# A change to a kernel

A Trainium2 kernel in Tile. Each change is traced through the code before it is run; then its result is given, and at the end why.

## The inputs

From the reference program:

~~~python
D_MODEL = 1024
BATCH = 1
SEQ = 1024
DEPTH = 1
HEAD_DIM = 64
N_ATTN_HEADS = 8
N_DELTA_HEADS = 8
ATTN_WIDTH = N_ATTN_HEADS * HEAD_DIM
DELTA_WIDTH = N_DELTA_HEADS * HEAD_DIM
MIX_WIDTH = ATTN_WIDTH + DELTA_WIDTH
DILATED_BRANCHES = ((128, 1), (512, 4), (2048, 16))
PAD_UNIT = 2048
N_BUCKETS = 32
MAX_DISTANCE = 2048
CONV_WIDTH = 4
CHUNK = 64
D_FF = (8 * D_MODEL + 3 * 256 - 1) // (3 * 256) * 256
IN_WIDTH = 3 * ATTN_WIDTH + 4 * DELTA_WIDTH + 2 * N_DELTA_HEADS
EPS = 1e-6
NEG_INF = -1e30
kernel_name = 'hybrid_dilated_attn_gated_deltanet_block'
_drawn_inputs = setup_inputs
def setup_inputs(seed: int = 0) -> dict:
    key = jax.random.key(seed)
    ks = jax.random.split(key, 20)
    f32 = jnp.float32
    def nrm(k, shape, scale):
        return jax.random.normal(k, shape, f32) * scale
    dt = jnp.exp(jax.random.uniform(ks[9], (DEPTH, N_DELTA_HEADS), f32,
                                    minval=math.log(1e-3), maxval=math.log(1e-1)))
    return {
        'x': nrm(ks[0], (BATCH, SEQ, D_MODEL), 1.0),
        'c': nrm(ks[1], (BATCH, D_MODEL), 1.0),
        'w_ada': nrm(ks[2], (DEPTH, D_MODEL, 6 * D_MODEL), 0.5 * D_MODEL ** -0.5),
        'b_ada': nrm(ks[3], (DEPTH, 6 * D_MODEL), 0.02),
        'norm_attn_g': 1.0 + nrm(ks[4], (DEPTH, D_MODEL), 0.05),
        'w_in': nrm(ks[5], (DEPTH, D_MODEL, IN_WIDTH), D_MODEL ** -0.5),
        'rel_bias': nrm(ks[6], (N_BUCKETS, N_ATTN_HEADS), 0.5),
        'conv_w': nrm(ks[7], (DEPTH, CONV_WIDTH, 3 * DELTA_WIDTH), CONV_WIDTH ** -0.5),
        'a_log': jnp.log(jax.random.uniform(ks[8], (DEPTH, N_DELTA_HEADS), f32, minval=1.0, maxval=16.0)),
        'dt_bias': dt + jnp.log(-jnp.expm1(-dt)),
        'delta_norm_g': 1.0 + nrm(ks[10], (DEPTH, HEAD_DIM), 0.05),
        'w_out': nrm(ks[11], (DEPTH, MIX_WIDTH, D_MODEL), MIX_WIDTH ** -0.5),
        'norm_ffn_g': 1.0 + nrm(ks[12], (DEPTH, D_MODEL), 0.05),
        'w_gate': nrm(ks[13], (DEPTH, D_MODEL, D_FF), D_MODEL ** -0.5),
        'w_up': nrm(ks[14], (DEPTH, D_MODEL, D_FF), D_MODEL ** -0.5),
        'w_down': nrm(ks[15], (DEPTH, D_FF, D_MODEL), D_FF ** -0.5),
        'final_norm_g': 1.0 + nrm(ks[16], (D_MODEL,), 0.05),
    }
def setup_inputs(seed=0):
    import zlib
    import numpy as np
    out = dict(_drawn_inputs(seed))
    spreads = {}
    factors = {'b_ada': 2.762,
     'norm_attn_g': 4.117,
     'rel_bias': 3.551,
     'delta_norm_g': 7.742,
     'norm_ffn_g': 4.118}
    for name, (base, spread) in spreads.items():
        noise = np.random.default_rng([zlib.crc32(name.encode()), seed]).standard_normal(out[name].shape)
        drawn = base * np.exp(spread * noise) if base else spread * noise
        out[name] = __import__('jax').numpy.asarray(drawn.astype(out[name].dtype))
    for name, factor in factors.items():
        out[name] = (out[name] * factor).astype(out[name].dtype)
    return out
~~~

## The kernel

This version passes the check below. Parts that the changes do not touch are left out, as marked.

~~~python
import math
from contextlib import ExitStack, contextmanager
import numpy as np
import concourse.bass as bass
import concourse.tile as tile
from concourse import mybir
from concourse.masks import make_identity
F32 = mybir.dt.float32
F32R = mybir.dt.float32r
AF = mybir.ActivationFunctionType
ALU = mybir.AluOpType
AX = mybir.AxisListType
PSUM = bass.MemoryType.PSUM
DRAM = bass.MemoryType.DRAM
P = 128
T = 1024
D = 1024
KT = D // P
TB = T // P
HALF = 512
FT = 22
NF = FT // 2
SKEW = 4
TCB = 3
MODS = 1.9
BURST = 4
EARLY = 1
LEVELS = ("z0", 4), ("z1", 24)
TAIL = 4
FRONT = 4 * 20.48 + 14 * 10.24
AHEADF = 3
XB, ETB, AT, AV = 5, 6, 1, 3
EPS = 1e-6
BIG = 1e30
WSLOT = 512
FILL = {
# ... lines 37 to 73 left out
def build(tc, I, out):
# ... lines 75 to 77 left out
    def pool(name, side="left", bufs=1, space=None):
        st = ExitStack()
        kw = {} if space is None else {"space": space}
        p = st.enter_context(
            tc.tile_pool(name=name, bufs=bufs, side=side, reuse_waits="tile", **kw)
        )
        return p, st
    ends = op(tc.tile_pool(name="ends", bufs=1, side="right"))
    ends.tile([P, 56], F32, name="end", tag="end")
    cp = op(tc.tile_pool(name="cp", bufs=1))
    dr = op(tc.tile_pool(name="dr", bufs=1, space=DRAM))
    def const(shape, name, dt=F32):
        return cp.tile(shape, dt, name=name, tag=name)
    def urgent():
        return tc.high_priority(offset=6000)
    ident = const([P, P], "ident")
# ... lines 94 to 107 left out
    def small(name, shape, src):
        t = const(shape, name)
        nc.sync.dma_start(t, src)
        return t
# ... lines 112 to 117 left out
    hh = [ph.tile([P, T], F32R, name=f"hh{k}", tag=f"hh{k}") for k in range(KT)]
    hl = [ph.tile([P, T], F32R, name=f"hl{k}", tag=f"hl{k}") for k in range(KT)]
    pg, spg = pool("pg", space=PSUM)
    def psb(name, tag, bufs):
        return pg.tile([P, HALF], F32, name=name, tag=tag, bufs=bufs)
    def gbank(name):
        return psb(name, "g", 2)
    def sbank(name):
        return psb(name, "s", 2)
    def tbank(name):
        return psb(name, "t", 2)
    def abank(name):
        return psb(name, "a", 1)
    def ybank(name):
        return psb(name, "y", 1)
    def start(name, tag, shape=None, dt=F32):
        n = {"xp": 2, "qk": 4, "lu": 5, "o": 2, "VN": 2, "R": 1, "tc": TCB, "yt": 1, "os": 1, "zl": 1}.get(tag, 2)
        return (pr if tag in ("dt", "xp") else pd).tile(shape or [P, T], dt, name=name, tag=tag, bufs=n)
# ... lines 136 to 146 left out
    for t, cs in zip(tbl, (slice(0, T), slice(T, T + P))):
# ... lines 148 to 150 left out
    mod = const([P, 48], "mod")
    G1 = const([P, KT], "G1")
    G2 = const([P, KT], "G2")
    R_d = dr.tile([8, 1152], F32, name="R_d")
    Rb_d = dr.tile([8, P, 1152], F32, name="Rb_d")
# ... lines 156 to 158 left out
        ps = tbank(f"ps_R{j}")
# ... lines 160 to 167 left out
    nc.vector.memset(sh1, 0.0)
    def rows4(ps, win, w, nt, last, first=False):
        v = w.rearrange("p (t j m) -> p j t m", j=4, m=32)
        for j in range(4):
            nc.tensor.matmul(
                ps[32 * j : 32 * j + 32, 0 : 32 * nt], win, v[:, j], start=first, stop=last, skip_group_check=True
            )
    def by_columns(ps, out, nt, add=None, shape=None, tag="os"):
        t = shape or start("turned", tag, [P, 256])
        nc.vector.transpose(t[:, 0 : 32 * nt], ps[:, 0 : 32 * nt])
        if add is None:
            nc.vector.tensor_copy(out, t[:, 0 : 32 * nt : 32])
        else:
            nc.vector.tensor_tensor(out=out, in0=t[:, 0 : 32 * nt : 32], in1=add, op=ALU.add)
    def wsplit(src, n, name, eng=None, hurry=True):
        raw = wp.tile([P, slot], F32, name=f"wr_{name}", tag="wr", bufs=3)
        hi = wp.tile([P, slot], F32R, name=f"wh_{name}", tag="wh", bufs=5)
        lo = wp.tile([P, slot], F32R, name=f"wl_{name}", tag="wl", bufs=5)
        with urgent() if hurry else ExitStack():
            nc.sync.dma_start(raw[:, :n], src)
            nc.scalar.copy(hi[:, :n], raw[:, :n])
            (eng or nc.gpsimd).tensor_tensor(
                out=lo[:, :n], in0=raw[:, :n], in1=hi[:, :n].bitcast(F32), op=ALU.subtract
            )
        return hi, lo
    first = [b(f"f{j}") for j, b in enumerate([gbank] * 2 + [sbank] * 2 + [tbank] * 2)]
# ... lines 194 to 199 left out
    def first_mm(bank, k):
        hf, j = bank // 4, bank % 4
        cs, w0 = slice(hf * HALF, (hf + 1) * HALF), slice(j * P, (j + 1) * P)
        for n_, (a, b) in enumerate(((ws[k][0], hh), (ws[k][1], hh), (ws[k][0], hl))):
            nc.tensor.matmul(
                first[bank], a[:, w0], b[k][:, cs], start=(k == 0 and n_ == 0), stop=(k == KT - 1 and n_ == 2)
            )
    wf = [start(f"wf{j}", ("dt", "xp")[j // 2], [P, 2, HALF]) for j in range(3)]
    wf = [wf[k // 2][:, k % 2] for k in range(5)]
    wf += [wp.tile([P, WSLOT], F32, name=f"wf{k}", tag="wr", bufs=3)[:, 0:HALF] for k in range(5, 8)]
    xts = [start(f"xt{k}", "lu" if k < 5 else ("vb" if k < 7 else "kd")) for k in range(KT)]
    def x_load(k):
        nc.sync.dma_start(xts[k], I["xT"][k * P : (k + 1) * P])
    def w_load(k):
        nc.sync.dma_start(wf[k], I["wfirst"][k])
    groups = ((9, 3), (12, 4), (0, 4), (4, 4))
    wms = {}
    def mod_load(g):
        t0, nt = groups[g]
        for i in range(4):
            w = start(f"wm{g}_{i}", "qk", [P, 2, 128 * nt])
            nc.sync.dma_start(
                w, I["wada"][256 * i : 256 * i + 256, P * t0 : P * (t0 + nt)].rearrange("(k p) n -> p k n", p=P)
            )
            wms[g, i] = w
    def mod_sum(g):
        t0, nt = groups[g]
        ps = pmod[g]
# ... lines 228 to 240 left out
    def scaled(k, n):
        nc.vector.tensor_tensor(
            out=wbg[:, k : k + n], in0=wba[:, k : k + n],
            in1=G1[:, k : k + n].unsqueeze(2).to_broadcast([P, n, 32]), op=ALU.mult,
        )
    def square(k):
        sq = sqs[k % 2]
        nc.scalar.activation(sq, xts[k], AF.Square)
        for j in range(4):
            nc.tensor.matmul(
                psq[32 * j : 32 * j + 32], ones[:, 0:32], sq[:, 256 * j : 256 * j + 256], start=False,
                stop=(k == KT - 1), skip_group_check=True,
            )
            nc.tensor.matmul(
                pba[32 * j : 32 * j + 32], wbg[:, k], xts[k][:, 256 * j : 256 * j + 256], start=False,
                stop=(k == KT - 1), skip_group_check=True,
            )
    V0 = 16
    vraw = [start(f"vraw{i}", ("kd", "kt")[i], [P, 2, HALF]) for i in range(2)]
    def v_load(s):
        for j in range(2):
            loads[0] = nc.sync.dma_start(vraw[s][:, j], I["wd"][V0 + j, s])
# ... lines 263 to 282 left out
    for k in range(KT):
        wr = wf[k]
        hi = wp.tile([P, WSLOT], F32R, name=f"wh_f{k}", tag="wh", bufs=5)
        lo = wp.tile([P, WSLOT], F32R, name=f"wl_f{k}", tag="wl", bufs=5)
# ... lines 287 to 298 left out
        for hf in range(2):
# ... lines 300 to 316 left out
    def v_slab(s, j):
        raw_ = vraw[s][:, j]
        hi = wp.tile([P, slot], F32R, name=f"wh_vd{j}_{s}", tag="wh", bufs=5)
        lo = wp.tile([P, slot], F32R, name=f"wl_vd{j}_{s}", tag="wl", bufs=5)
        n = slice(0, HALF)
        with urgent():
            nc.scalar.copy(hi[:, n], raw_[:, n])
            nc.gpsimd.tensor_tensor(out=lo[:, n], in0=raw_[:, n], in1=hi[:, n].bitcast(F32), op=ALU.subtract)
        vs[s, j] = hi, lo
    def first_end(bank):
        for k in range(KT - 3, KT):
            first_mm(bank, k)
# ... lines 329 to 336 left out
    def rs_out(i):
        nc.vector.memset(psq, 0.0)
        nc.tensor.matmul(
            psq, ones[32 * i : 32 * i + 1, :], rr[32 * i : 32 * i + 1, :], start=False, stop=True, skip_group_check=True
        )
        nc.scalar.copy(rs[:, 256 * i : 256 * i + 256], psq)
    for i, bank in enumerate((2, 3, 0, 1)):
# ... lines 344 to 367 left out
        ps = aux[:, P * i : P * i + P]
# ... lines 369 to 377 left out
    def first_out(bank):
        hf = bank // 4
        cs = slice(hf * HALF, (hf + 1) * HALF)
        nc.vector.tensor_tensor(out=xps[bank % 4][:, cs], in0=first[bank], in1=rs[:, cs], op=ALU.mult)
    def normed(k, hf):
        cs = slice(hf * HALF, (hf + 1) * HALF)
        if k % 3 < 2 or hf == 0:
            nc.vector.scalar_tensor_tensor(
                out=xts[k][:, cs], in0=xts[k][:, cs], scalar=G1[:, k : k + 1], in1=rs[:, cs], op0=ALU.mult, op1=ALU.mult
            )
        else:
            nc.gpsimd.tensor_tensor(out=xts[k][:, cs], in0=xts[k][:, cs], in1=rs[:, cs], op=ALU.mult)
    def split(k, hf):
        xt, cs = xts[k], slice(hf * HALF, (hf + 1) * HALF)
# ... lines 392 to 403 left out
    vxp = {j: pr.tile([P, T], F32, name=f"xp_v{j}", tag="xp", bufs=2) for j in range(2)}
    for bank in (2, 3, 0, 1):
        first_out(bank)
    fbv = const([P, 2], "fbv")
    for hf in range(2):
        cs = slice(hf * HALF, (hf + 1) * HALF)
# ... lines 410 to 415 left out
        def step(k, js):
            w0 = slice((k % 4) * P, (k % 4 + 1) * P)
            for j in js:
                wh, wl = vs[k // 4, j]
                for n_, (a, b) in enumerate(((wh, hh), (wh, hl), (wl, hh))):
                    nc.tensor.matmul(
                        banks[j], a[:, w0], b[k][:, cs], start=(k == 0 and n_ == 0), stop=(k == KT - 1 and n_ == 2)
                    )
# ... lines 424 to 437 left out
        cs = slice(0, T if j < 2 else HALF)
# ... lines 439 to 444 left out
    def scratch(name, n, shape):
        return [dr.tile(shape, F32, name=f"{name}{i}_d") for i in range(n)]
    class _:
# ... lines 448 to 450 left out
        G = dr.tile([64, P], F32, name="G_d")
# ... lines 452 to 458 left out
        R = Rb_d
        x2 = scratch("x2", 2, [4, P, D])
        xp = scratch("xp", 2 * KT, [P, HALF])
        g2 = dr.tile([KT, P], F32, name="g2_d")
        ao = [scratch(f"ao{i}_", NF, [P, HALF]) for i in range(7)]
        wt = [scratch(f"wt{i}_", NF, [P, HALF]) for i in range(4)]
    def conv(ci, xp, dst):
        nc.scalar.activation(dst, xp, AF.Copy, scale=cw[:, ci, 3:4])
        for s_ in range(1, 4):
            nc.vector.scalar_tensor_tensor(
                out=dst[:, s_:T], in0=xp[:, 0 : T - s_], scalar=cw[:, ci, 3 - s_ : 4 - s_], in1=dst[:, s_:T],
                op0=ALU.mult, op1=ALU.add,
            )
        nc.scalar.activation(dst, dst, AF.Silu)
    kd, qd = {}, {}
    last, taken = [None], [None]
    fill = [None]
    used = [0.0]
    def ahead(us):
        some = us > 0
        while us > 0:
            w = next(fill[0], None)
            if w is None:
                break
            us -= w
            used[0] += w
        return some and last[0] is not None
    @contextmanager
    def turn(name):
        with tc.issue_after(last[0].ins) if ahead(FILL.get(name, 0)) else ExitStack():
            yield
    def gemm(ps, slabs, mh, ml, cs):
        n = len(slabs) * 4 * 3
        i = 0
        for (wh, wl), k0 in slabs:
            for k4 in range(4):
                w0 = slice(k4 * P, (k4 + 1) * P)
                for a, b in ((wh, mh), (wh, ml), (wl, mh)):
                    last[0] = nc.tensor.matmul(ps, a[:, w0], b[k0 + k4][:, cs], start=(i == 0), stop=(i == n - 1))
                    i += 1
                yield 0.64
    def proj_d(col, name, evac):
        slabs = [(wsplit(I["wd"][col, s], 512, f"{name}_{s}"), 4 * s) for s in range(2)]
        for hf in range(2):
            ps = gbank(f"g_{name}_{hf}")
            yield from gemm(ps, slabs, hh, hl, slice(hf * HALF, (hf + 1) * HALF))
            evac(hf, ps)
    def proj_t(src, n, name, evac, slabs=()):
        slabs = list(slabs) + [
            wsplit(src[s], 2 * n, f"{name}_{s}", nc.vector if (name, s) == ("z1", 3) else None)
            for s in range(len(slabs), 4)
        ]
        for tb in range(TB):
# ... lines 512 to 521 left out
            evac(tb, ps)
    def run(gen):
        for _w in gen:
            pass
    for q in range(2):
        ps = gbank(f"g_qd{q}")
        cs = slice(HALF, T)
# ... lines 529 to 531 left out
    def z_evac(g):
        def f(tb, ps):
            zt = pv.tile([P, 256], F32, name=f"zt{g}_{tb}", tag="ev", bufs=4)
            with urgent():
                taken[0] = nc.scalar.activation(zt, ps[:, 0:256], AF.Silu)
            with held():
                nc.sync.dma_start(_.zg[TB * g + tb], zt)
        return f
    def c64(name):
        return const([P, 64], name)
# ... lines 542 to 546 left out
    def per_head(v):
        return v.rearrange("p (g h) -> p g h", g=2).unsqueeze(2).to_broadcast([P, 2, 8, 4])
    def v4(t):
        return t.rearrange("p (g n h) -> p g n h", g=2, n=8)
# ... lines 551 to 560 left out
    def decays():
# ... lines 562 to 567 left out
        ps = tbank("ps_G")
        nc.tensor.matmul(ps[:, 0:64], tri, t2, start=True, stop=True)
        nc.scalar.mul(Gc, ps[:, 0:64], -1.0)
        ps = tbank("ps_Gl")
# ... lines 572 to 576 left out
        ps = tbank("ps_GT")
        nc.tensor.transpose(ps[:64, 0:P], Gc, ident)
        GT = pd.tile([64, P], F32, name="GT", tag="nbpT", bufs=1)
# ... lines 580 to 582 left out
    S = [[const([P, P], f"S{q}_{i}") for i in range(3)] for q in range(2)]
# ... lines 584 to 586 left out
    def bc(v, n):
        return v.unsqueeze(len(v.shape)).to_broadcast(list(v.shape) + [n])
    sel = {}
    def delta_rows(g):
        dts = []
        for hl_ in range(4):
            dt_ = pd.tile([P, 8, P], F32, name=f"dt{g}_{hl_}", tag="lu", bufs=5)
# ... lines 594 to 606 left out
    def delta_norms(g):
        n = {}
        for name in ("rk", "eq", "nbp", "nbg", "kds", "lr"):
            n[name] = pd.tile([P, 8, 4], F32, name=f"{name}{g}", tag=name, bufs=2)
        return n
    def delta_turn(g, kind, q, src, norms=None, keep=False):
        hp = 2 * g + q
        if keep:
            ktt = pd.tile([P, 8, P], F32, name=f"kt{hp}", tag="kt", bufs=2)
        for hf in range(2):
# ... lines 617 to 623 left out
            if norms:
                sq = pd.tile([P, HALF], F32, name=f"sq{kind}{hp}_{hf}", tag="tm", bufs=1)
# ... lines 626 to 634 left out
    def delta_prep(g, st, norms, kt, lts):
        rk, eq, nbp, nbg, kds, lr = (norms[k] for k in ("rk", "eq", "nbp", "nbg", "kds", "lr"))
        gs = slice(32 * g, 32 * g + 32)
        def g3(t):
            return t[:, gs].rearrange("p (n h) -> p n h", n=8)
# ... lines 640 to 656 left out
        ps = tbank(f"ps_bp{g}")
        nc.tensor.transpose(ps[:32, 0:P], nbp.rearrange("p n h -> p (n h)"), ident)
        nbpT = pd.tile([32, P], F32, name=f"nbpT{g}", tag="nbpT", bufs=1)
# ... lines 660 to 662 left out
        for q in range(2):
            hp = 2 * g + q
            two = [pd.tile([P, 8, P], F32, name=f"qk{g}_{2 * q + e}", tag="qk", bufs=4) for e in range(2)]
# ... lines 666 to 695 left out
        for q in range(2):
# ... lines 697 to 703 left out
            eb = pr.tile([P, 8, P], F32, name=f"eb{hp}", tag="dt", bufs=2)
# ... lines 705 to 718 left out
    def held():
        return tc.issue_after(gate[0].ins) if gate[0] else ExitStack()
    def delta_rows_in(g, st):
        nt = pr.tile([P, 32, 32], F32, name=f"nt{g}", tag="dt", bufs=2)
        rows = nc.sync.dma_start(nt.rearrange("p j i -> p (j i)"), _.lt[g])
        bpr = pd.tile([P, 32], F32, name=f"bpr{g}", tag="nbpT", bufs=1)
        nc.sync.dma_start(
            bpr, bass.AP(tensor=_.bp[g].tensor, offset=_.bp[g][0:1, :].offset, ap=[[32, P], [1, 32]])
        )
        st["nt"] = nt, bpr
        return rows
    def delta_v(g, st, vps, rows):
        st["vb"] = []
        for q in range(2):
            hp = 2 * g + q
            vd = pd.tile([P, T], F32, name=f"vd{hp}", tag="lu", bufs=5)
# ... lines 735 to 737 left out
            vb = pd.tile([P, 8, P], F32, name=f"vb{hp}", tag="vb", bufs=2)
# ... lines 739 to 752 left out
    def delta_inverse(g, st):
# ... lines 754 to 757 left out
        tt = pr.tile([P, 32, 32], F32, name=f"tt{g}", tag="dt", bufs=2)
# ... lines 759 to 761 left out
        for j in range(31):
            m = 31 - j
            tmp = pd.tile([P, 256], F32, name=f"tm{g}_{j}", tag="tm", bufs=1)
# ... lines 765 to 773 left out
        tn = pr.tile([P, 32, 32], F32, name=f"tn{g}", tag="dt", bufs=2)
# ... lines 775 to 779 left out
        def head(hl_):
# ... lines 781 to 783 left out
            U = pd.tile([P, 8, P], F32, name=f"U{g}_{hl_}", tag="lu", bufs=5)
            st["U"].append(U)
            tc_ = pd.tile([P, 8, 64], F32, name=f"tc_{g}_{hl_}", tag="tc", bufs=TCB)
            t64, c2 = tc_[0:64], tc_[64:128]
            cs = pd.tile([P, 8, 32], F32, name=f"cs{g}_{hl_}", tag="cs", bufs=2)
# ... lines 789 to 837 left out
        for step in range(3 * SKEW + 8):
            for h in heads:
                next(h, None)
            if step % SKEW == 0 and step // SKEW < 4:
                if step == 0:
                    hold(*LEVELS[g])
                    front, evicted, quiet[0] = last[0].ins, taken[0], True
                heads.append(head(step // SKEW))
                with tc.issue_after(front):
                    next(heads[-1])
        quiet[0] = False
    def delta_scan(g, st):
        def state(n):
# ... lines 851 to 854 left out
            VN = pd.tile([P, 4, 64], F32, name=f"VN{g}_{n}", tag="VN", bufs=2)
            R = pd.tile([P, 4, 64], F32, name=f"R{g}_{n}", tag="R", bufs=1) if n > 0 else None
# ... lines 857 to 900 left out
        def readout(n, VN, So):
            tk = slice(n * P, (n + 1) * P)
            ps = (abank if g == 0 else sbank)(f"o{g}_{n}")
            with turn(f"so{g}_{n}"):
                for q in range(2):
                    if n > 0:
                        nc.tensor.matmul(
                            ps[:, q * P : (q + 1) * P], qd[2 * g + q][:, tk], So[q], start=True, stop=False,
                            skip_group_check=True,
                        )
                    for e in range(2):
                        h = 2 * q + e
                        nc.tensor.matmul(
                            ps[:, 64 * h : 64 * h + 64], st["qks"][h][:, n, :], VN[:, h, :], start=(n == 0),
                            stop=True, skip_group_check=True,
                        )
            o = pd.tile([P, 4, 64], F32, name=f"o{g}_{n}", tag="o", bufs=2)
            nc.scalar.copy(o.rearrange("p h d -> p (h d)"), ps[:, 0:256])
            zt = pd.tile([P, 256], F32, name=f"zl{g}_{n}", tag="zl", bufs=1)
            nc.sync.dma_start(zt, _.zg[TB * g + n])
            sq = pd.tile([P, 4, 64], F32, name=f"os{g}_{n}", tag="os", bufs=1)
            nc.gpsimd.tensor_tensor(out=sq, in0=o, in1=o, op=ALU.mult)
            f = pd.tile([P, 4], F32, name=f"of{g}_{n}", tag="of", bufs=2)
# ... lines 924 to 933 left out
        def flip(n, o):
            tk = slice(n * P, (n + 1) * P)
            ps = sbank(f"yt{g}_{n}")
            with turn(f"sy{g}_{n}"):
                for q in range(2):
                    nc.tensor.transpose(
                        ps[:, q * P : (q + 1) * P], o[:, 2 * q : 2 * q + 2, :].rearrange("p h d -> p (h d)"), ident
                    )
            yt = pd.tile([P, 2, P], F32, name=f"yt{g}_{n}", tag="yt", bufs=1)
            nc.scalar.copy(yt.rearrange("p q t -> p (q t)"), ps[:, 0:256])
            nc.sync.dma_start(_.yd[g][:, :, tk].rearrange("q p t -> p q t"), yt)
# ... lines 945 to 952 left out
    QA, KA, QD, KD, VD = 0, 4, 8, 12, 16
    def va_evac(c):
        def f(tb, ps):
            t = pv.tile([P, 256], F32, name=f"va{c}_{tb}", tag="ev", bufs=4)
            with urgent():
                taken[0] = nc.scalar.copy(t, ps[:, 0:256])
            with held():
                nc.sync.dma_start(_.va[c][:, :, tb].rearrange("i p d -> p i d"), t.rearrange("p (i d) -> p i d", i=2))
        return f
    def spill(name, dst):
        def f(hf, ps):
            for i in range(2):
                t = pv.tile([P, 256], F32, name=f"sp_{name}_{hf}_{i}", tag="ev", bufs=4)
                with urgent():
                    taken[0] = nc.scalar.copy(t, ps[:, 256 * i : 256 * i + 256])
                with held():
                    nc.sync.dma_start(dst[:, HALF * hf + 256 * i : HALF * hf + 256 * i + 256], t)
        return f
    def va_end(c):
        f = va_evac(c)
        def g(tb, ps):
            f(tb, ps)
            if c == 0:
                nc.sync.dma_start(Rb_d[tb], R_d[tb : tb + 1, :].to_broadcast([P, 1152]))
        return g
    def modulation():
        pm = ybank("mods")
        def load(i, k0):
            ws_ = []
            for k in range(k0, k0 + BURST, 2):
                w = pr.tile([P, 2, HALF], F32, name=f"wm_{i}_{k}", tag="raw", bufs=BURST)
                t0 = 16 + 4 * i
                with urgent(), tc.issue_after(last[0].ins if i + k0 > 0 else loads[0].ins), held():
                    nc.sync.dma_start(
                        w,
                        I["wada"][k * P : (k + 2) * P, t0 * P : t0 * P + HALF].rearrange("(k p) n -> p k n", p=P),
                    )
                ws_ += [w[:, 0], w[:, 1]]
            return ws_
        bursts = [(i, k0) for i in range(8) for k0 in range(0, KT, BURST)]
        ws_ = load(*bursts[0])
        for b, (i, k0) in enumerate(bursts):
            t0 = 16 + 4 * i
            ps = pm[:, P * (i % 4) : P * (i % 4 + 1)]
            after = load(*bursts[b + 1]) if b + 1 < len(bursts) else None
            for k, w in enumerate(ws_, k0):
                with tc.issue_after(last[0].ins) if last[0] else ExitStack():
                    rows4(ps, cc[:, k : k + 32], w, 4, k == KT - 1, k == 0)
            ws_ = after
            if k0 + BURST == KT:
                with urgent():
                    nc.scalar.copy(tri, ps)
                    by_columns(tri, mod[:, t0 : t0 + 4], 4, bada[:, t0 : t0 + 4], shape=t12)
            yield
        nc.vector.scalar_tensor_tensor(
            out=G2, in0=mod[:, 32:40], scalar=1.0, in1=gff, op0=ALU.add, op1=ALU.mult
        )
    done = set()
    mods = modulation()
    def others():
        def group1(which):
            for i, (kind, col) in enumerate((("kd", KD), ("qd", QD), ("vd", VD))):
                if kind in which:
                    for q in range(2):
                        yield from proj_d(col + 2 + q, f"{kind}{2 + q}", spill(f"{kind}{q}", _.pj[2 * i + q]))
                    done.add(kind)
# ... lines 1019 to 1032 left out
    def mixed():
        t = 0.0
        for c in others():
            yield c
            t += c
            if t > BURST * MODS and not quiet[0]:
                t = 0.0
                next(mods, None)
    quiet = [False]
    fill[0] = mixed()
    def hold(what, us):
        until(lambda: what in done)
        ahead(us)
    def until(ready):
        while not ready():
            used[0] += next(fill[0])
    def fetch(i, name):
        xp = pr.tile([P, T], F32, name=f"xp_{name}", tag="xp", bufs=2)
        nc.sync.dma_start(xp, _.pj[i])
        return xp
    def delta_early():
        for j in range(4):
            kind, q = ("k", j) if j < 2 else ("q", j - 2)
            t = pr.tile([P, T], F32, name=f"cv{j}", tag="dt", bufs=2)
            conv((4 if kind == "k" else 0) + 2 + q, fetch(j, f"{kind}{2 + q}"), t)
            delta_turn(1, kind, q, t, norms=norms[1])
            nc.sync.dma_start(_.cv[j], t)
    marks = {}
    norms = [delta_norms(g) for g in range(2)]
    def delta(g):
        st = {}
        kt = []
        for j in range(4):
            kind, q = ("k", j) if j < 2 else ("q", j - 2)
            hp = 2 * g + q
            t = pd.tile([P, T], F32, name=f"{kind}d{hp}", tag=f"{kind}d", bufs=2)
# ... lines 1069 to 1078 left out
        delta_prep(g, st, norms[g], kt[0:2], delta_rows(g))
        rows = delta_rows_in(g, st)
        if g == 1:
            until(lambda: "vd" in done)
        delta_v(g, st, [lambda q=q: vxp[q] if g == 0 else fetch(4 + q, f"v{2 + q}") for q in range(2)], rows)
        delta_inverse(g, st)
        until(lambda: ("z0", "z1")[g] in done)
# ... lines 1086 to 1090 left out
    until(lambda: EARLY - 1 in done)
    run(mods)
    sd.close()
    pa, sa = pool("pa")
    turns = [0]
    def scores(name):
        turns[0] += 1
        return abank(name) if turns[0] % 3 == 0 else sbank(name)
    yh, yl = {}, {}
    def att_tile(name, h, n, dt=F32):
        if name in ("QS", "KS"):
            p, tag, n = (pa, name, 1) if h % 3 == 2 else (pr, {"QS": "xp", "KS": "dt"}[name], 2)
        else:
            p, tag = pa, name
        return p.tile([P, T], dt, name=f"{name}{h}", tag=tag, bufs=n)
    def late(hp, n):
        return ExitStack() if hp else tc.issue_after(marks[n].ins)
    def att_load(hp):
        va = pa.tile([P, TB, P], F32, name=f"va{hp}", tag="va", bufs=2)
        hs, raws, ng = [], [], []
        for e in range(2):
# ... lines 1112 to 1114 left out
            raws.append([pr.tile([P, T], F32, name=f"raw{kk}_{h}", tag="raw", bufs=BURST) for kk in (0, 4)])
# ... lines 1116 to 1126 left out
        for e in range(2):
            QS, KS, KL = hs[e]
# ... lines 1129 to 1141 left out
    def att_score(hp, qb, e):
# ... lines 1143 to 1146 left out
        X = pa.tile([P, T], F32, name=f"X{h}_{qb}", tag="X", bufs=XB)
        sc = cp.tile([P, 4], F32, name=f"sc{h}_{qb}", tag="sc", bufs=6)
# ... lines 1149 to 1168 left out
    def att_turn(hp, qb, e, X):
        h = 2 * hp + e
        et = pa.tile([P, TB, P], F32, name=f"et{h}_{qb}", tag="et", bufs=ETB)
# ... lines 1172 to 1183 left out
    def att_value(hp, qb, ets):
# ... lines 1185 to 1191 left out
        mm = None
        with turn(f"y{hp}_{qb}"), urgent():
            for i, (q, kb, e) in enumerate(parts):
                with tc.issue_after(mm.ins) if i else ExitStack():
                    ins = nc.tensor.matmul(
# ... lines 1197 to 1201 left out
        if qb % 4 == 3:
            cs = slice((qb - 3) * P, (qb + 1) * P)
            if hp < EARLY:
                t = pa.tile([P, HALF], F32, name=f"yo{hp}_{qb}", tag="xo", bufs=3)
                nc.scalar.copy(t, yps)
                nc.sync.dma_start(_.ya[hp][:, cs], t)
                return
            nc.scalar.copy(yh[hp][:, cs], yps)
            nc.vector.tensor_tensor(out=yl[hp][:, cs], in0=yps, in1=yh[hp][:, cs].bitcast(F32), op=ALU.subtract)
    def attend(switch):
        units = [(hp, qb) for hp in range(4) for qb in range(TB)]
        xs, ets = {}, {}
        for i in range(len(units) + AV):
            if i >= AV and units[i - AV] == (EARLY, 3):
                switch()
            if i < len(units):
# ... lines 1218 to 1221 left out
                if i < EARLY * TB + 3 + AV:
                    ahead((FRONT - used[0]) / (EARLY * TB + 3 + AV - i))
                if qb >= 2 and hp < 3 and hp + 1 in done and hp + 1 not in loaded:
                    loaded[hp + 1] = att_load(hp + 1)
                xs[i] = [att_score(hp, qb, e) for e in range(2)]
            if AT <= i < len(units) + AT:
                hp, qb = units[i - AT]
                ets[i - AT] = [att_turn(hp, qb, e, xs[i - AT][e]) for e in range(2)]
                del xs[i - AT]
            if i >= AV and units[i - AV][1] % 2:
                hp, qb = units[i - AV]
                att_value(hp, qb, [ets.pop(i - AV - 1), ets.pop(i - AV)])
    def out_delta():
        for d in range(KT):
            slabs = [(wsplit(I["wo"][d, 1], 512, f"wo{d}_1"), 4)]
            for hf in range(2):
                cs = slice(hf * HALF, (hf + 1) * HALF)
                xo = pa.tile([P, HALF], F32, name=f"xo{d}_{hf}", tag="xo", bufs=3)
                nc.sync.dma_start(xo, I["xT"][d * P : (d + 1) * P, cs])
                ps = gbank(f"wo{d}_1_{hf}")
                yield from gemm(ps, slabs, yh, yl, cs)
                with urgent():
                    nc.vector.scalar_tensor_tensor(
                        out=xo, in0=ps, scalar=mod[:, 16 + d : 17 + d], in1=xo, op0=ALU.mult, op1=ALU.add,
                    )
                nc.sync.dma_start(_.xp[2 * d + hf], xo)
    def y_load(k, src, gain=None):
        for hf in range(2):
            cs = slice(hf * HALF, (hf + 1) * HALF)
            r = pa.tile([P, HALF], F32, name=f"ydr{k}_{hf}", tag="xo", bufs=3)
            nc.sync.dma_start(r, src[:, cs])
            if gain is None:
                nc.scalar.copy(yh[k][:, cs], r)
                nc.vector.tensor_tensor(out=yl[k][:, cs], in0=r, in1=yh[k][:, cs].bitcast(F32), op=ALU.subtract)
            else:
                nc.scalar.mul(yh[k][:, cs], r, gain)
                nc.vector.scalar_tensor_tensor(
                    out=yl[k][:, cs], in0=r, scalar=gain, in1=yh[k][:, cs].bitcast(F32), op0=ALU.mult, op1=ALU.subtract
                )
    def switch():
        run(fill[0])
        sh_.close()
        p1_, st1 = pool("py", side="right")
        p2_, st2 = pool("pyd", side="right")
        closing.extend((st1, st2))
        for k in range(KT):
            p_ = p1_ if k < 4 else p2_
            yh[k] = p_.tile([P, T], F32R, name=f"yh{k}", tag=f"yh{k}")
            yl[k] = p_.tile([P, T], F32R, name=f"yl{k}", tag=f"yl{k}")
# ... lines 1271 to 1276 left out
    for k in range(EARLY):
        y_load(k, _.ya[k])
    run(fill[0])
    ps = abank("g2t")
    nc.tensor.transpose(ps[:KT, 0:P], mod[:, 40:48], ident)
    g2c = const([KT, P], "g2c")
    nc.scalar.copy(g2c, ps[:KT, 0:P])
# ... lines 1284 to 1292 left out
    def x2_turn(d, hf, t, bank=None):
        ps = (bank or (abank if (hf, d % 3) == (1, 0) else tbank))(f"x2t{d}_{hf}")
        for b in range(4):
            nc.tensor.transpose(ps[:, b * P : (b + 1) * P], t[:, b * P : (b + 1) * P], ident)
        xt = px.tile([P, 4, P], F32, name=f"xt2_{d}_{hf}", tag="m", bufs=5)
        nc.scalar.copy(xt.rearrange("p b d -> p (b d)"), ps)
        nc.sync.dma_start(
            _.x2[hf][:, :, d * P : (d + 1) * P].rearrange("b p d -> p b d"), xt
        )
    behind = []
    x2 = {}
    HB = {}
    def h2_block(p, name):
        HB[name] = [
            tuple(p.tile([P, HALF], F32R, name=f"{name}{w}{k}", tag=f"{name}{w}{k}") for w in "hl") for k in range(4)
        ]
    def h2_split(name, k, src, lo_eng, copy=None):
        hi, lo = HB[name][k]
        (copy or nc.scalar.copy)(hi, src)
        lo_eng.tensor_tensor(out=lo, in0=src, in1=hi.bitcast(F32), op=ALU.subtract)
    for name in ("H11", "H21"):
        h2_block(pf, name)
    acc = px.tile([P, HALF], F32, name="acc2_0", tag="m", bufs=5)
    for i, (ks, hf) in enumerate(((range(4), 0), (range(4), 1), (range(4, 8), 1), (range(4, 8), 0))):
        for d in ks:
            x2[d, hf] = px.tile([P, HALF], F32, name=f"x2_{d}_{hf}", tag=f"x{i}", bufs=4)
    def norm2(hf, acc, ps, pb):
        r4 = r8[:, 4 * hf : 4 * hf + 4]
        rs = pe.tile([P, HALF], F32, name=f"rs2_{hf}", tag="u0", bufs=2)
        dg = pe.tile([P, 4, P], F32, name=f"dg2_{hf}", tag="u0", bufs=2)
        with urgent():
            for tb in range(4):
                nc.tensor.matmul(ps[:, tb : tb + 1], acc[:, tb * P : (tb + 1) * P], ones[:, 0:1], start=True, stop=True)
# ... lines 1326 to 1334 left out
    def normed2(d, hf):
        t = x2[d, hf]
        nc.vector.scalar_tensor_tensor(
            out=t, in0=t, scalar=G2[:, d : d + 1], in1=rs, op0=ALU.mult, op1=ALU.mult
        )
        nc.scalar.activation(t, t, AF.Identity, bias=mod[:, 24 + d : 25 + d])
    def slab_early(s):
        raw = wp.tile([P, slot], F32, name=f"er{s}", tag="wr", bufs=3)
        hi = pe.tile([P, HALF], F32R, name=f"eh{s}", tag="eh", bufs=2)
        lo = pe.tile([P, HALF], F32R, name=f"el{s}", tag="el", bufs=2)
        nc.sync.dma_start(raw, I["wg"][0, s])
        nc.scalar.copy(hi, raw)
        nc.gpsimd.tensor_tensor(out=lo, in0=raw, in1=hi.bitcast(F32), op=ALU.subtract)
        return hi, lo
    for hf in range(2):
        cs = slice(hf * HALF, (hf + 1) * HALF)
        if hf == 1:
            acc = px.tile([P, HALF], F32, name="acc2_1", tag="m", bufs=5)
            slabs0 = [slab_early(s) for s in range(2)]
        for d in range(KT):
            slabs = [(wsplit(I["wo"][d, 0], 512, f"wo{d}_0_{hf}"), 0)]
            t = x2[d, hf]
            nc.sync.dma_start(t, _.xp[2 * d + hf])
            ps = (gbank, sbank)[d % 2](f"wo{d}_0_{hf}")
            run(gemm(ps, slabs, yh, yl, cs))
            with urgent():
                nc.vector.scalar_tensor_tensor(
                    out=t, in0=ps, scalar=mod[:, 16 + d : 17 + d], in1=t, op0=ALU.mult, op1=ALU.add,
                )
            behind.append((d, hf, t))
            if len(behind) > 2:
                with tc.issue_after(last[0].ins):
                    x2_turn(*behind.pop(0))
            if d == 0:
                nc.scalar.activation(acc, t, AF.Square)
            else:
                sq = px.tile([P, HALF], F32, name=f"sq2_{hf}_{d}", tag="m", bufs=5)
                nc.scalar.activation(sq, t, AF.Square)
# ... lines 1373 to 1383 left out
    def fbank(name):
        return pq.tile([P, HALF], F32, name=name, tag="f", bufs=8)
# ... lines 1386 to 1392 left out
    def raw_load(src, name, more=False):
        if more:
            t = po2.tile([P, HALF], F32, name=f"wr2_{name}", tag="wr2", bufs=6)
        else:
            t = wq.tile([P, HALF], F32, name=f"wr_{name}", tag="wr", bufs=6)
        with urgent():
            nc.sync.dma_start(t, src)
        return t
    def parts(src, name, eng=None, p=None):
        n = 5 if p is None else 2 * TAIL
        hi = (p or wq).tile([P, HALF], F32R, name=f"wh_{name}", tag="wh", bufs=n)
        lo = (p or wq).tile([P, HALF], F32R, name=f"wl_{name}", tag="wl", bufs=n)
        with urgent():
            nc.scalar.copy(hi, src)
            (eng or nc.vector).tensor_tensor(out=lo, in0=src, in1=hi.bitcast(F32), op=ALU.subtract)
        return hi, lo
    def up_mm(ps, src, name, what, first=True, pr=None):
        wh, wl = pr or parts(src, name)
        for k in range(4):
            w0 = slice(k * P, (k + 1) * P)
            bh, bl = HB[what][k]
            for n_, (a, b) in enumerate(((wh, bh), (wh, bl), (wl, bh))):
                nc.tensor.matmul(
                    ps, a[:, w0], b, start=(first and k == 0 and n_ == 0), stop=(k == 3 and n_ == 2),
                    skip_group_check=True,
                )
    def sub(out, a, b, eng=None):
        (eng or nc.vector).tensor_tensor(out=out, in0=a, in1=b, op=ALU.subtract)
    def add(out, a, b, eng=None):
        (eng or nc.vector).tensor_tensor(out=out, in0=a, in1=b, op=ALU.add)
    def up_first(f, w, raws, prs=(None, None)):
        a, b = fbank(f"{w}a{f}"), fbank(f"{w}b{f}")
        up_mm(a, raws[0], f"{w}{f}_11", "H11", pr=prs[0])
        p1 = po.tile([P, HALF], F32, name=f"p1_{w}{f}", tag="p1", bufs=6)
        with urgent():
            nc.scalar.copy(p1, a)
        up_mm(b, raws[1], f"{w}{f}_12", "H21", pr=prs[1])
        with urgent():
            add(p1, b, p1)
        return a, p1
    def raws_first(f, w):
        return [raw_load(I[w][f, s], f"{w}{f}_1{s}") for s in range(2)]
    def rest_sums(p, f, w, raws, a21, a22):
        s1, s2 = (p.tile([P, HALF], F32, name=f"{w}{f}_s{i}", tag="s", bufs=2) for i in (1, 2))
        with urgent():
            add(s1, a21, a22)
            sub(s2, s1, raws[0])
            sub(a21, raws[0], a21)
        return s1, s2
    def rest_begin(f, w, a, sums):
        c = fbank(f"{w}c{f}")
        up_mm(a, sums[1], f"{w}{f}_s2", "T2", first=False)
        up_mm(c, sums[0], f"{w}{f}_s1", "T1")
        return c
    def up_rest(f, w, a, raws):
# ... lines 1448 to 1450 left out
        else:
            a21, a22 = (raw_load(I[w][NF + f, s], f"{w}{f}_2{s}", True) for s in range(2))
            s1, s2 = rest_sums(po2 if w == "wu" else ps_, f, w, raws, a21, a22)
            c = rest_begin(f, w, a, (s1, s2))
        if (f, w) == (0, "wg"):
            u2, r5 = (pe.tile([P, HALF], F32, name=f"{w}{f}_u{i}", tag="u0", bufs=2) for i in (2, 5))
        else:
            u2, r5 = (po2.tile([P, HALF], F32, name=f"{w}{f}_u{i}", tag="u", bufs=4) for i in (2, 5))
        with urgent():
            nc.scalar.copy(u2, a)
            sub(s2, a12, s2)
            nc.scalar.copy(r5, c)
        up_mm(a, a21, f"{w}{f}_s3", "T3", first=False)
        with urgent():
            add(r5, a, r5)
        up_mm(c, s2, f"{w}{f}_s4", "H22", first=False)
        with urgent():
            add(u2, c, u2)
        up_mm(a, a22, f"{w}{f}_22", "T4", first=False)
        return u2, r5, a
    def keep(i, f, src):
        nc.sync.dma_start(_.ao[i][f], src)
    def gate_first(f, w):
        raws = raws_first(f, w)
        a, c11 = up_first(f, w, raws)
        return a, c11, raws
    def silu(out, src):
        with urgent():
            nc.scalar.activation(out, src, AF.Silu)
    def up_end(f, first):
        ag, g11, rg = first["wg"] if first else gate_first(f, "wg")
        silu(g11, g11)
        if first:
            rg = again0 if f == 0 else raws_first(f, "wg")
        g12, g22, bank = up_rest(f, "wg", ag, rg)
        g21 = po2.tile([P, HALF], F32, name=f"g21_{f}", tag="g", bufs=2)
        silu(g12, g12)
        silu(g22, g22)
        silu(g21, bank)
        au, c11, ru = first["wu"] if first else gate_first(f, "wu")
        a11, a12, a21, a22 = (po2.tile([P, HALF], F32, name=f"a{i}_{f}", tag=f"a{i}", bufs=1) for i in (11, 12, 21, 22))
        nc.vector.tensor_tensor(out=a11, in0=g11, in1=c11, op=ALU.mult)
        keep(0, f, a11)
        if first:
            ru = raws_first(f, "wu")
        u12, u22, bank = up_rest(f, "wu", au, ru)
# ... lines 1497 to 1499 left out
        s1, s2, s4 = (po2.tile([P, HALF], F32, name=f"as{f}_{i}", tag="as", bufs=2) for i in (1, 2, 4))
# ... lines 1501 to 1505 left out
        keep(4, f, a21)
        with urgent():
            nc.vector.tensor_tensor(out=a12, in0=g21, in1=bank, op=ALU.mult)
        keep(2, f, a12)
        sub(s4, a12, s2)
        keep(5, f, s4)
    def wd_sums(f):
        wd = {
            (j, s): raw_load(I["wdn"][(NF * j + f) * P : (NF * j + f + 1) * P, s * HALF : (s + 1) * HALF], f"wd{f}_{j}{s}", True)
            for s in (1, 0) for j in range(2)
        }
        t1, t2 = ((po2, ps_)[f % 2].tile([P, HALF], F32, name=f"wt{f}_{i}", tag="s", bufs=2) for i in (1, 2))
        sub(t1, wd[0, 1], wd[0, 0])
        sub(t2, wd[1, 1], t1)
        sub(wd[0, 1], wd[1, 1], wd[0, 1])
        sub(wd[1, 0], wd[1, 0], t2)
        for i, t in enumerate((t1, t2, wd[0, 1], wd[1, 0])):
            nc.sync.dma_start(_.wt[i][f], t)
    a0, c0_ = up_first(0, "wg", (None, None), slabs0)
    with urgent():
        rs = norm2(1, acc, fbank("ssq2_1"), fbank("rsb2_1"))
    while behind:
        x2_turn(*behind.pop(0), bank=fbank)
    early = [{w: gate_first(f, w) if (f, w) != (0, "wg") else (a0, c0_, None) for w in ("wg", "wu")} for f in range(AHEADF)]
    again0 = raws_first(0, "wg")
    a2s = [raw_load(I["wg"][NF, s], f"wg0_2{s}") for s in range(2)]
    rest0 = rest_sums(ps_, 0, "wg", again0, *a2s) + tuple(a2s)
    t2 = []
    for k in range(4):
# ... lines 1535 to 1537 left out
        t = px.tile([P, HALF], F32, name=f"t2_{k}", tag="m", bufs=5)
# ... lines 1539 to 1553 left out
    po2, so2 = pool("po2")
    for f in range(NF):
        up_end(f, early[f] if f < AHEADF else None)
        for i in {0: (), 1: (), NF - 2: (NF - 4, NF - 3), NF - 1: (NF - 2, NF - 1)}.get(f, (f - 2,)):
            wd_sums(i)
    so2.close()
# ... lines 1560 to 1565 left out
    g2r = pz.tile([P, D], F32, name="g2r", tag="g2r")
    nc.sync.dma_start(g2r, bass.AP(tensor=_.g2.tensor, offset=_.g2[0:1, :].offset, ap=[[0, P], [1, D]]))
    gfr = pz.tile([P, D], F32, name="gfr", tag="gfr")
    nc.sync.dma_start(gfr, I["gfin"].to_broadcast([P, D]))
    dsl = [slice(s * HALF, (s + 1) * HALF) for s in range(2)]
    def wdn_src(i, f):
        def at(j, s):
            return I["wdn"][(NF * j + f) * P : (NF * j + f + 1) * P, s * HALF : (s + 1) * HALF]
        return {0: at(0, 0), 2: at(1, 0), 5: at(1, 1)}.get(i) if i in (0, 2, 5) else _.wt[{3: 0, 1: 1, 4: 2, 6: 3}[i]][f]
    def down_parts(i, f, p=None):
        a = raw_load(_.ao[i][f], f"da{i}_{f}")
        b = raw_load(wdn_src(i, f), f"db{i}_{f}")
        if p is not None:
            with urgent():
                nc.vector.tensor_tensor(out=b, in0=b, in1=g2r[:, dsl[0]], op=ALU.mult)
        return parts(a, f"da{i}_{f}", p=p), parts(b, f"db{i}_{f}", p=p)
    def down_mm(bank, b, pr, f, first, last):
        (ah, al_), (wh, wl) = pr
        ts_ = slice(b * P, (b + 1) * P)
        for n_, (a, w) in enumerate(((ah, wh), (ah, wl), (al_, wh))):
            nc.tensor.matmul(
                bank[b], a[:, ts_], w, start=(first and n_ == 0), stop=(last and n_ == 2), skip_group_check=True,
            )
    ends = []
    held = {}
    def down(i, bank, first, end, tail=None):
        pr = {}
        n = NF - TAIL if tail else NF
        for f in range(n):
            pr[f] = down_parts(i, f)
            for b in range(4):
                down_mm(bank, b, pr[f], f, first and f == 0, f == n - 1)
            if i == 5 and f % 2 == 1 and len(held) < TAIL:
                t = NF - TAIL + len(held)
                held[t] = down_parts(6, t, pz)
            if f % 2 == 1 and ends:
                ends.pop(0)()
        while ends:
            ends.pop(0)()
        if tail:
            with urgent():
                last = [end(b) for b in range(4)]
        for b in range(4):
            if tail:
                for f in range(n, NF):
                    down_mm(tail, b, held[f], f, f == n, f == NF - 1)
                with urgent():
                    last[b]()
            else:
                ends.append(end(b))
    def sums(name):
        return [pz.tile([P, HALF], F32, name=f"{name}_{b}", tag=f"{name}{b}") for b in range(4)]
    def four(name):
        return [fbank(f"{name}{b}") for b in range(4)]
# ... lines 1620 to 1622 left out
    def x_in(l, s, b):
        x = pz.tile([P, HALF], F32, name=f"xr{l}{s}{b}", tag="xr", bufs=4)
        nc.sync.dma_start(x, _.x2[l][b, :, dsl[s]])
        return x
    def square(l, s, b, t):
        sq = pz.tile([P, HALF], F32, name=f"sq3_{l}{s}{b}", tag="sq3", bufs=2)
        nc.scalar.activation(sq, t, AF.Square, scale=1.0 / 32, accum_out=rn[:, 4 * l + b, s : s + 1])
    def half_end(l, s, b, src, t, x):
        nc.vector.tensor_tensor(out=t, in0=src, in1=g2r[:, dsl[s]], op=ALU.mult)
        nc.vector.tensor_tensor(out=t, in0=t, in1=x, op=ALU.add)
        square(l, s, b, t)
        if s == l:
            r = rn[:, 4 * l + b]
            nc.vector.tensor_tensor(out=r[:, 2:3], in0=r[:, s : s + 1], in1=eps1, op=ALU.add)
            nc.vector.tensor_tensor(out=t, in0=t, in1=gfr[:, dsl[s]], op=ALU.mult)
# ... lines 1638 to 1651 left out
    def last_end(src, more):
        def at(b):
            x = x_in(1, 0, b)
            t = y[1, 0][b]
            nc.vector.tensor_tensor(out=t, in0=src[b], in1=g2r[:, dsl[0]], op=ALU.mult)
            nc.vector.tensor_tensor(out=t, in0=t, in1=x, op=ALU.add)
            def go():
                nc.vector.tensor_tensor(out=t, in0=more[b], in1=t, op=ALU.add)
                square(1, 0, b, t)
                row_out(1, b)
            return go
        return at
    def copy_end(dst, src):
        return lambda b: lambda: nc.scalar.copy(dst[b], src[b])
    def sum_end(l, s, src, other, row):
        def at(b):
            x = x_in(l, s, b)
            def go():
                t = y[l, s][b]
                add(t, src[b], other[b])
                half_end(l, s, b, t, t, x)
                if row:
                    row_out(l, b)
            return go
        return at
    X, Y = four("X"), four("Y")
# ... lines 1678 to 1684 left out
    W = four("W")
# ... lines 1686 to 1690 left out
def _bucket_table():
    d = 1023 - np.arange(1152)
    dist_f = np.maximum(d, 1).astype(np.float32)
    large = 16 + (np.log(dist_f / np.float32(16)) / np.float32(math.log(128)) * np.float32(16)).astype(np.int32)
    bucket = np.where(d < 16, d, np.minimum(large, 31))
    count = sum(((d >= 0) & (d % r == 0) & (d <= w)).astype(int) for w, r in ((128, 1), (512, 4), (2048, 16)))
    t = np.zeros((33, 1152), np.float32)
    ok = count > 0
    t[bucket[ok], np.nonzero(ok)[0]] = 1.0
    t[32] = np.where(ok, np.log(np.maximum(count, 1)), -BIG).astype(np.float32)
    return t
def _layout(x, c, w_ada, b_ada, norm_attn_g, w_in, rel_bias, conv_w, a_log, dt_bias,
            delta_norm_g, w_out, norm_ffn_g, w_gate, w_up, w_down, final_norm_g):
    A = {k: np.asarray(v) for k, v in locals().items() if k not in ("A",)}
    ct = np.ascontiguousarray
    def halves(w):
        n = w.shape[1] // P
        return ct(w.reshape(2, 4, P, n, P).transpose(3, 0, 2, 1, 4).reshape(n, 2, P, 512))
    def quarters(w):
        n = w.shape[1]
        return ct(w.reshape(4, 2, P, n).transpose(0, 2, 1, 3).reshape(4, P, 2 * n))
    def cols(v):
        return ct(v.reshape(-1, P).T)
    w = A["w_in"][0]
    qa, ka, va, qd, kd, vd, z, b, a = np.split(w, np.cumsum([512] * 7 + [8]), axis=1)
    first = np.concatenate([kd[:, :256], qd[:, :256]], axis=1)
    return {
        "xT": ct(A["x"][0].T),
# ... lines 1719 to 1728 left out
        "ng": ct(np.tile(A["delta_norm_g"].reshape(64), 2).reshape(P, 1)),
        "wfirst": ct(first.reshape(KT, P, 512)),
        "wd": halves(np.concatenate([qa, ka, qd, kd, vd], axis=1)),
        "wba": ct(np.concatenate([b, a, np.zeros((D, 16), np.float32)], axis=1).reshape(KT, P, 32).transpose(1, 0, 2)),
# ... lines 1733 to 1736 left out
        "tbl": _bucket_table(),
        "wo": halves(A["w_out"][0]),
        "wg": halves(A["w_gate"][0]),
        "wu": halves(A["w_up"][0]),
        "wdn": ct(A["w_down"][0]),
    }
def kernel(**inputs):
# ... lines 1744 to 1747 left out
    for name, a in _layout(**inputs).items():
        arrays[f"in_{name}"] = a
        aps[name] = nc.dram_tensor(f"in_{name}", a.shape, mybir.dt.from_np(a.dtype), kind="ExternalInput").ap()
    out = nc.dram_tensor("out", (T, D), F32, kind="ExternalOutput").ap()
# ... lines 1752 to 1756 left out
~~~

## The check

Each version is built for the chip and then run in the instruction-level simulator with its race detector on. The run must end, and the outputs must be finite and agree with the reference within bounds. A version can fail by a data race, a semaphore race, a deadlock, NaN or inf, wrong values, a read of memory that it has not written, or a refusal by the build. The simulator fills memory that was never written with NaN and refuses most reads of bytes that still belong to an earlier tile. Tile gives a tile its slot at its first write; tiles of one tag take their slots in the order in which the code first writes them, while other ready work may be reordered; a deadlock over slots is found when the kernel is built.

## Change 1, to the kernel above

~~~diff
--- before.py
+++ after.py
@@ -1581,11 +1581,13 @@
         return parts(a, f"da{i}_{f}", p=p), parts(b, f"db{i}_{f}", p=p)
     def down_mm(bank, b, pr, f, first, last):
         (ah, al_), (wh, wl) = pr
-        ts_ = slice(b * P, (b + 1) * P)
         for n_, (a, w) in enumerate(((ah, wh), (ah, wl), (al_, wh))):
-            nc.tensor.matmul(
-                bank[b], a[:, ts_], w, start=(first and n_ == 0), stop=(last and n_ == 2), skip_group_check=True,
-            )
+            for i in range(4):
+                c, rows = b + (i + i // 2) % 2, slice(64 * (i % 2), 64 * (i % 2) + 64)
+                nc.tensor.matmul(
+                    bank[c], a[rows, c * P : (c + 1) * P], w[rows], start=(first and n_ == 0 and i < 2),
+                    stop=(last and n_ == 2 and i > 1), skip_group_check=True,
+                )
     ends = []
     held = {}
     def down(i, bank, first, end, tail=None):
@@ -1593,7 +1595,7 @@
         n = NF - TAIL if tail else NF
         for f in range(n):
             pr[f] = down_parts(i, f)
-            for b in range(4):
+            for b in (0, 2):
                 down_mm(bank, b, pr[f], f, first and f == 0, f == n - 1)
             if i == 5 and f % 2 == 1 and len(held) < TAIL:
                 t = NF - TAIL + len(held)
@@ -1607,7 +1609,7 @@
                 last = [end(b) for b in range(4)]
         for b in range(4):
             if tail:
-                for f in range(n, NF):
+                for f in range(n, NF) if b % 2 == 0 else ():
                     down_mm(tail, b, held[f], f, f == n, f == NF - 1)
                 with urgent():
                     last[b]()
~~~

### Trace

1. The diff, hunk by hunk.
   - Hunk 1, `down_mm`: `ts_` goes. Each of the three hi/lo products becomes four matmuls with a contraction of 64 partitions. They write `bank[c]`, where `c` is `b` or `b + 1`; `rows` is 0:64 or 64:128 of both operands, and start/stop depend on `i`.
   - Hunk 2, the main loop of `down`: `b` runs over (0, 2) instead of 0 to 3.
   - Hunk 3, the tail of `down`: the matmul loop runs only for even `b`; `last[b]()` still runs for all four.
   - No pool tag, `bufs` count, DMA or semaphore call is altered. The banks are the `fbank` tiles `[P, HALF]` F32, one 2 KiB bank each.

2. Indices for b = 0, by `c = b + (i + i // 2) % 2`.
   - i = 0: c = 0, rows 0:64.
   - i = 1: c = 1, rows 64:128.
   - i = 2: (2 + 1) % 2 = 1, so c = 1, rows 0:64.
   - i = 3: (3 + 1) % 2 = 0, so c = 0, rows 64:128.
   
   Bank 0 gets both contraction halves, from i = 0 and i = 3; bank 1 gets both, from i = 1 and i = 2. For b = 2 the same holds with banks 2 and 3. Columns are `c * P : (c + 1) * P`, the token block of the destination bank, so each sum holds the same 128 products as before. The sums are complete.

3. Are the operands legal? `a[rows, ...]` is [64, 128] and `w[rows]` is [64, 512], both F32R tiles from `parts`. Both start at the same partition, 0 or 64, which the Trainium skill (TensorE) gives among the allowed row positions 0/32/64/96. The output is 128 partitions from 0 and 512 fp32 columns, exactly one bank. Every partition of `hi` and `lo` is written by the copy and the subtract in `parts`. Legal, and nothing unwritten is read.

4. Do the accumulate flags lose a half? `start=(first and n_ == 0 and i < 2)`: in the first product i = 0 starts bank b and i = 1 starts bank b + 1. They are the first matmul of the group in each bank. i = 2 and i = 3 have start False and add. `stop` is set on i = 2 (bank b + 1) and i = 3 (bank b) of n_ = 2, the last write of each. A middle trip, f = 5, has neither flag and only adds. In queue order the flags give the right sum.

5. Does the tail still feed each `last[b]()`? For b = 0 the loop over f = 7 to 10 (NF = 11, TAIL = 4) fills `tail[0]` and `tail[1]`, then `last[0]()` reads `more[0]`. For b = 1 the loop is `()`, and `last[1]()` reads `more[1]`, already complete. b = 2 fills 2 and 3, and b = 3 only reads. `held[f]` holds four entries, made at i == 5 for odd f = 1, 3, 5, 7. The readers come after their writers in the program, so Tile puts a wait on each. Closed.

6. Slots: `parts` still gives `wh`/`wl` tiles with n = 5, and `pr[f]` is last read by the b = 2 call as it was by b = 3. No first write moves relative to another of its tag, and no tile is added. A deadlock over slots does not arise from these lines.

7. Which matmuls can be in the array together? The old matmuls used all 128 rows, hence one row tile, so each had to follow the last. The new ones use two row tiles. Number the queue for f = 0, b = 0:
   - M0: bank 0, rows 0:64.
   - M1: bank 1, rows 64:128.
   - M2: bank 1, rows 0:64.
   - M3: bank 0, rows 64:128.
   - M4 (n_ = 1, i = 0): bank 0, rows 0:64.
   - M5: bank 1, rows 64:128.
   
   The Trainium skill (TensorE) states that matmuls on different row groups run concurrently, with starts about 4 ns apart, while start and end stay in program order. M0 and M1 overlap in different banks, which is harmless and is the evident aim.

8. Does M2 overlap M1? M2 needs rows 0:64, which M0 frees; M0 ends before M1. M2 does not share a row with M1, so nothing in the array makes it follow M1's end. Both write bank 1, all four quadrants, all 512 columns. The same holds for M3 and M4 on bank 0. In a later trip, the last product's i = 3 (bank b, rows 64:128) of f = 5, b = 0 is followed by b = 2, bank 2, so that border is clean. The inner borders M1/M2, M3/M4, M5/M6 and so on recur in every call.

9. Is in-order completion enough to close it? The Trainium skill (PSUM) states that different row tiles may not access the same PSUM bank at the same time, and that software has to synchronise them. Two such TensorE writes to one bank and quadrant raise a collision at 4 or more columns; here there are 512. In-order start and end does not keep two streams out of the bank at once, so it does not close the suspicion.

10. Does Tile add a wait? M1 and M2 both sit on the TensorE queue. For a same-bank pair on that engine Tile gives queue order only, and this is documented as insufficient across row tiles. The remedy it names is a separate PSUM tile per row tile. Here each bank takes both row tiles. No `issue_after`, semaphore or full-array matmul stands between M1 and M2, and `issue_after` would only order the issue. `skip_group_check=True` concerns accumulation groups and adds no wait. The suspicion stands.

11. Could it stay hidden? `down` is called in left-out lines, but those calls trace nothing between two matmuls of one `down_mm` call, since the four of each product are traced in one inner loop. Other ready TensorE work is not shown there. `row_out` is left out and only consumes results after the sums.

12. Weighing. Indices, flags, operand bounds, tail readers and slots all close. The remaining fault is M1/M2 on bank b + 1 and M3/M4 on bank b: two row tiles accumulating in one bank with nothing but queue order. It occurs in the first `down` call and in every one after. The values in queue order would be right, so the expected failure is a PSUM bank conflict reported as a race. The doubt left is whether the race detector treats two writes of one TensorE queue as unordered.

Verdict before the run: it fails with a data race (chance of passing: 20 in 100).

### Result

The version failed with a data race.

~~~text
PsumBankConflict: PSUM bank conflict (core 0): PE WRITE(X1_12436) and the earlier PE WRITE(X1_12436) both use PSUM bank 6, partitions 0-31, and nothing orders them: the earlier instruction is PE instruction #6359 and engine PE is only synchronized with PE instructions through #6333. PSUM collision: two Tensor Engine matmuls from different row tiles (stationary operands at SBUF partitions 64 and 0, tiling mode 64x128) write the same PSUM bank quadrant (partitions 0-127 and 0-127) without ordering. The PE array runs different row tiles of one tiling mode concurrently; on trn2 this is NRT error 1004 (PSUM_COLLISION) at 4 or more fp32 columns per matmul and silently wrong sums at 1-2 columns.
Prior Instruction I-12456 :  PE Matmult out=[dt.float32@X1_12436_set:[[512, 128], [1, 512]]] in=[dt.float32r@wh_db0_0_12451_set+32768:[[512, 64], [1, 512]], dt.float32r@wh_da0_0_12447_set+32896:[[512, 64], [1, 128]]] start_tensor_calc=True stop_tensor_calc=False tile_size=(64, 128) tile_position=(64, 0) 
Current Instruction I-12457 :  PE Matmult out=[dt.float32@X1_12436_set:[[512, 128], [1, 512]]] in=[dt.float32r@wh_db0_0_12451_set:[[512, 64], [1, 512]], dt.float32r@wh_da0_0_12447_set+128:[[512, 64], [1, 128]]] start_tensor_calc=False stop_tensor_calc=False tile_size=(64, 128) tile_position=(0, 0) 
~~~

## Trying a fix

Steps 8 to 10 found it: prior #6359, I-12456, rows 64:128 into X1, is M1; I-12457, rows 0:64, is M2. A repair can supply a completion wait at each row-tile switch. Separate banks per row tile would exceed eight; a Vector read between phases supplies it.

~~~diff
--- before.py
+++ after.py
@@ -1580,13 +1580,16 @@
                 nc.vector.tensor_tensor(out=b, in0=b, in1=g2r[:, dsl[0]], op=ALU.mult)
         return parts(a, f"da{i}_{f}", p=p), parts(b, f"db{i}_{f}", p=p)
-    def down_mm(bank, b, pr, f, first, last):
+    def down_mm(bank, b, half, pr, first):
         (ah, al_), (wh, wl) = pr
         for n_, (a, w) in enumerate(((ah, wh), (ah, wl), (al_, wh))):
-            for i in range(4):
-                c, rows = b + (i + i // 2) % 2, slice(64 * (i % 2), 64 * (i % 2) + 64)
+            for i in range(2):
+                c, rows = b + (i + half) % 2, slice(64 * i, 64 * i + 64)
                 nc.tensor.matmul(
-                    bank[c], a[rows, c * P : (c + 1) * P], w[rows], start=(first and n_ == 0 and i < 2),
-                    stop=(last and n_ == 2 and i > 1), skip_group_check=True,
+                    bank[c], a[rows, c * P : (c + 1) * P], w[rows], start=(first and n_ == 0 and half == 0),
+                    stop=(n_ == 2), skip_group_check=True,
                 )
+        with urgent():
+            for c in (b, b + 1):
+                nc.vector.tensor_copy(G1[:, c : c + 1], bank[c][:, 0:1])
     ends = []
     held = {}
@@ -1596,6 +1599,7 @@
         for f in range(n):
             pr[f] = down_parts(i, f)
-            for b in (0, 2):
-                down_mm(bank, b, pr[f], f, first and f == 0, f == n - 1)
+            for half in range(2):
+                for b in (0, 2):
+                    down_mm(bank, b, half, pr[f], first and f == 0)
             if i == 5 and f % 2 == 1 and len(held) < TAIL:
                 t = NF - TAIL + len(held)
@@ -1611,5 +1615,6 @@
             if tail:
                 for f in range(n, NF) if b % 2 == 0 else ():
-                    down_mm(tail, b, held[f], f, f == n, f == NF - 1)
+                    for half in range(2):
+                        down_mm(tail, b, half, held[f], f == n)
                 with urgent():
                     last[b]()
~~~

Within one phase each bank sees one row tile, while its neighbour takes the other. Before the switch, Vector reads both banks; Tile makes that read wait for the last product and the next phase wait for the read. The read after the second phase covers later trips and calls. G1 serves as scratch, so no space is added; its printed uses end earlier. Remaining risks are a left-out reader of G1, or a second fault hidden by the first. Chance of passing: 83 in 100.

The patched version passed the check.

The pass confirms that a Vector read between the phases orders the row tiles in each bank. The patched version was not run on a chip. The fault is cured: the paired row tiles stay, and each bank switch now waits for completion. `G1` as scratch relies on left-out lines not reading it later. No run tested the reads after the second phase alone.

## Why change 1 failed

The deciding rule, from the message and the Trainium skill (PSUM), is that different row tiles run concurrently and may not access one bank at the same time; queue order does not separate them. In the original passing kernel one full 128-row matmul per product meant a single row tile for each bank of `down`. A chip would be harmed: 512 columns is far above the 4 at which error 1004 is raised.

The trace in hindsight. The forecast before the first run was right. Steps 8 to 10 decided it, and they hold: step 8 found two row tiles in one bank, step 9 found in-order completion no cure, and step 10 found that Tile adds only queue order. The result settles step 12's doubt: the detector does treat two writes of the PE queue from different row tiles of one tiling mode to the same PSUM bank and quadrant as unordered. Step 10 named a separate PSUM tile per row tile as the remedy; the patched version shows that a completion wait through another engine also serves.

To carry over. When a matmul's contraction is split into row tiles, list the queue in order and check that matmuls from different row tiles of one tiling mode never write the same PSUM bank and quadrant without a completion wait or an explicit drain between them; queue order does not separate them and Tile adds nothing more between two TensorE writes to one tile, so row tiles of one mode that would share a bank and quadrant need separate banks or quadrants, or a wait (such as through a read by another engine) or an explicit drain at each switch.
